# Weight-buffer guard for the third chunk of the second block's first projection, and the order of the matmuls of the two chunks before it

A Trainium2 kernel in raw Bass, reviewed for correctness before it was run.

## The reference

~~~python
import jax, jax.numpy as jnp
from jax import lax
import numpy as np
import math
D_MODEL = 1024
BATCH = 1
SEQ = 512
DEPTH = 2
N_A_LAYERS = DEPTH // 2
N_B_LAYERS = DEPTH - N_A_LAYERS
EPS = 1e-6
CHUNK = 128
A_WIDTH = 2 * D_MODEL
A_GROUP_WIDTH = 256
A_GROUPS = A_WIDTH // A_GROUP_WIDTH
HEAD_DIM = 128
DILATED_GROUPS = ((128, 1), (512, 4), (2048, 16))
N_GROUPS = len(DILATED_GROUPS)
Q_HEADS_PER_GROUP = D_MODEL // HEAD_DIM
KV_HEADS_PER_GROUP = 2
Q_PER_KV = Q_HEADS_PER_GROUP // KV_HEADS_PER_GROUP
N_Q_HEADS = N_GROUPS * Q_HEADS_PER_GROUP
N_KV_HEADS = N_GROUPS * KV_HEADS_PER_GROUP
B_WIDTH = Q_HEADS_PER_GROUP * HEAD_DIM
BAND = 128
def rms_norm(x, g):
    xf = x.astype(jnp.float32)
    y = xf * lax.rsqrt(jnp.mean(xf * xf, axis=-1, keepdims=True) + EPS)
    return (y * g.astype(jnp.float32)).astype(x.dtype)
def ada_mod(c, w, b, n):
    h = jax.nn.silu(c) @ w + b
    return jnp.split(h[:, None, :], n, axis=-1)
def alibi_slopes():
    h = jnp.arange(1, N_Q_HEADS + 1, dtype=jnp.float32)
    return jnp.exp2(-8.0 * h / N_Q_HEADS)
def to_dilated(t, d):
    b, s = t.shape[:2]
    rest = t.shape[2:]
    span = d * BAND
    sp = -(-s // span) * span
    t = jnp.pad(t, [(0, 0), (0, sp - s)] + [(0, 0)] * len(rest))
    t = t.reshape((b, sp // d, d) + rest)
    t = jnp.swapaxes(t, 1, 2)
    return t.reshape((b, d, sp // span, BAND) + rest)
def from_dilated(t, s):
    b, d, nb = t.shape[:3]
    rest = t.shape[4:]
    t = t.reshape((b, d, nb * BAND) + rest)
    t = jnp.swapaxes(t, 1, 2)
    return t.reshape((b, nb * BAND * d) + rest)[:, :s]
def band_keys(t):
    prev = jnp.pad(t[:, :, :-1], [(0, 0), (0, 0), (1, 0)] + [(0, 0)] * 3)
    return jnp.concatenate([prev, t], axis=3)
def gmlp_layer(x, c, ada_w, ada_b, norm_g, w_in, sgu_g, w_s, b_s, w_out):
    bsz, s, _ = x.shape
    shift, scale, gate = ada_mod(c, ada_w, ada_b, 3)
    h = rms_norm(x, norm_g) * (1 + scale) + shift
    u, v, z = jnp.split(h @ w_in, 3, axis=-1)
    u = jax.nn.gelu(u)
    v = rms_norm(jax.nn.gelu(v), sgu_g)
    v = v.reshape(bsz, s // CHUNK, CHUNK, A_GROUPS, A_GROUP_WIDTH)
    w_causal = jnp.tril(w_s)
    mixed = jnp.einsum('gts,bcsge->bctge', w_causal, v) + b_s.T[None, None, :, :, None]
    y = u * mixed.reshape(bsz, s, A_WIDTH) * jax.nn.silu(z)
    return x + gate * (y @ w_out)
def shared_kv(x, c, ada_w, ada_b, norm_g, w_kv, k_norm_g):
    bsz, s, _ = x.shape
    shift, scale = ada_mod(c, ada_w, ada_b, 2)
    h = rms_norm(x, norm_g) * (1 + scale) + shift
    k, v = jnp.split(h @ w_kv, 2, axis=-1)
    k = rms_norm(k.reshape(bsz, s, N_KV_HEADS, HEAD_DIM), k_norm_g)
    v = v.reshape(bsz, s, N_KV_HEADS, HEAD_DIM)
    groups = []
    for g, (window, d) in enumerate(DILATED_GROUPS):
        hs = slice(g * KV_HEADS_PER_GROUP, (g + 1) * KV_HEADS_PER_GROUP)
        groups.append((band_keys(to_dilated(k[:, :, hs], d)),
                       band_keys(to_dilated(v[:, :, hs], d))))
    return groups
def dilated_group_attn(q, kb, vb, slopes, window, d):
    s = q.shape[1]
    ql = to_dilated(q, d)
    bsz, _, nb = ql.shape[:3]
    ql = ql.reshape(bsz, d, nb, BAND, KV_HEADS_PER_GROUP, Q_PER_KV, HEAD_DIM)
    sc = jnp.einsum('brnikgh,brnjkh->brnkgij', ql, kb, preferred_element_type=jnp.float32)
    i = jnp.arange(BAND)[:, None]
    j = jnp.arange(2 * BAND)[None, :]
    dq = BAND + i - j
    key_idx = (jnp.arange(nb)[:, None, None] - 1) * BAND + j
    valid = (dq >= 0) & (dq <= window // d) & (key_idx >= 0)
    bias = -slopes.astype(jnp.float32).reshape(KV_HEADS_PER_GROUP, Q_PER_KV)[:, :, None, None] \
        * (d * dq).astype(jnp.float32)
    sc = jnp.where(valid[:, None, None], sc + bias, -jnp.inf)
    m = jnp.max(sc, axis=-1, keepdims=True)
    p = jnp.exp(sc - m)
    l = jnp.sum(p, axis=-1, keepdims=True)
    o = jnp.einsum('brnkgij,brnjkh->brnikgh', p / l, vb.astype(jnp.float32))
    lse = jnp.moveaxis((m + jnp.log(l))[..., 0], -1, 3)
    o = from_dilated(o.reshape(bsz, d, nb, BAND, Q_HEADS_PER_GROUP, HEAD_DIM), s)
    lse = from_dilated(lse.reshape(bsz, d, nb, BAND, Q_HEADS_PER_GROUP), s)
    return o, lse
def dilated_layer(x, c, kv_groups, ada_w, ada_b, norm_g, w_in, q_norm_g, w_out):
    bsz, s, _ = x.shape
    shift, scale, gate = ada_mod(c, ada_w, ada_b, 3)
    h = rms_norm(x, norm_g) * (1 + scale) + shift
    qz = h @ w_in
    q = qz[..., :N_Q_HEADS * HEAD_DIM].reshape(bsz, s, N_Q_HEADS, HEAD_DIM)
    z = qz[..., N_Q_HEADS * HEAD_DIM:]
    q = rms_norm(q, q_norm_g) * (HEAD_DIM ** -0.5)
    slopes = alibi_slopes()
    outs, lses = [], []
    for g, (window, d) in enumerate(DILATED_GROUPS):
        hs = slice(g * Q_HEADS_PER_GROUP, (g + 1) * Q_HEADS_PER_GROUP)
        kb, vb = kv_groups[g]
        o, lse = dilated_group_attn(q[:, :, hs], kb, vb, slopes[hs], window, d)
        outs.append(o)
        lses.append(lse)
    alpha = jax.nn.softmax(jnp.stack(lses), axis=0)
    o = jnp.sum(alpha[..., None] * jnp.stack(outs), axis=0).astype(x.dtype)
    y = o.reshape(bsz, s, B_WIDTH) * jax.nn.silu(z)
    return x + gate * (y @ w_out)
def first_inputs(seed: int = 0) -> dict:
    key = jax.random.key(seed)
    ks = jax.random.split(key, 24)
    nrm = lambda k, shape, sc: jax.random.normal(k, shape, jnp.float32) * sc
    D = D_MODEL
    return {
        "x": nrm(ks[0], (BATCH, SEQ, D), 1.0),
        "c": nrm(ks[1], (BATCH, D), 1.0),
        "a_ada_w": nrm(ks[2], (N_A_LAYERS, D, 3 * D), 0.5 * D ** -0.5),
        "a_ada_b": nrm(ks[3], (N_A_LAYERS, 3 * D), 0.01),
        "a_norm_g": 1.0 + nrm(ks[4], (N_A_LAYERS, D), 0.05),
        "a_w_in": nrm(ks[5], (N_A_LAYERS, D, 3 * A_WIDTH), D ** -0.5),
        "a_sgu_g": 1.0 + nrm(ks[6], (N_A_LAYERS, A_WIDTH), 0.05),
        "a_w_spatial": nrm(ks[7], (N_A_LAYERS, A_GROUPS, CHUNK, CHUNK), 0.5 * CHUNK ** -0.5),
        "a_b_spatial": 1.0 + nrm(ks[8], (N_A_LAYERS, A_GROUPS, CHUNK), 0.01),
        "a_w_out": nrm(ks[9], (N_A_LAYERS, A_WIDTH, D), A_WIDTH ** -0.5),
        "kv_ada_w": nrm(ks[10], (D, 2 * D), 0.5 * D ** -0.5),
        "kv_ada_b": nrm(ks[11], (2 * D,), 0.01),
        "kv_norm_g": 1.0 + nrm(ks[12], (D,), 0.05),
        "w_kv": nrm(ks[13], (D, 2 * N_KV_HEADS * HEAD_DIM), D ** -0.5),
        "k_norm_g": 1.0 + nrm(ks[14], (HEAD_DIM,), 0.05),
        "b_ada_w": nrm(ks[15], (N_B_LAYERS, D, 3 * D), 0.5 * D ** -0.5),
        "b_ada_b": nrm(ks[16], (N_B_LAYERS, 3 * D), 0.01),
        "b_norm_g": 1.0 + nrm(ks[17], (N_B_LAYERS, D), 0.05),
        "b_w_in": nrm(ks[18], (N_B_LAYERS, D, N_Q_HEADS * HEAD_DIM + B_WIDTH), D ** -0.5),
        "b_q_norm_g": 1.0 + nrm(ks[19], (N_B_LAYERS, HEAD_DIM), 0.05),
        "b_w_out": nrm(ks[20], (N_B_LAYERS, B_WIDTH, D), B_WIDTH ** -0.5),
    }
def first_block(x, c, a_ada_w, a_ada_b, a_norm_g, a_w_in, a_sgu_g, a_w_spatial, a_b_spatial,
              a_w_out, kv_ada_w, kv_ada_b, kv_norm_g, w_kv, k_norm_g, b_ada_w, b_ada_b,
              b_norm_g, b_w_in, b_q_norm_g, b_w_out):
    kv_groups = None
    for layer in range(DEPTH):
        if layer < N_A_LAYERS:
            x = gmlp_layer(x, c, a_ada_w[layer], a_ada_b[layer], a_norm_g[layer], a_w_in[layer],
                           a_sgu_g[layer], a_w_spatial[layer], a_b_spatial[layer], a_w_out[layer])
        else:
            if layer == N_A_LAYERS:
                kv_groups = shared_kv(x, c, kv_ada_w, kv_ada_b, kv_norm_g, w_kv, k_norm_g)
            lb = layer - N_A_LAYERS
            x = dilated_layer(x, c, kv_groups, b_ada_w[lb], b_ada_b[lb], b_norm_g[lb], b_w_in[lb],
                              b_q_norm_g[lb], b_w_out[lb])
    return x
DEPTH_2 = 1
HEAD_DIM_2 = 64
FOX_HEADS = 8
DIFF_HEADS = 4
FOX_WIDTH = FOX_HEADS * HEAD_DIM_2
DIFF_WIDTH = DIFF_HEADS * 2 * HEAD_DIM_2
MIX_WIDTH = FOX_WIDTH + DIFF_WIDTH
IN_WIDTH = 3 * FOX_WIDTH + FOX_HEADS + 3 * DIFF_WIDTH
D_FF = ((8 * D_MODEL // 3 + 255) // 256) * 256
BLOCK_Q = 128
def _rms(x, g):
    xf = x.astype(jnp.float32)
    y = xf * lax.rsqrt(jnp.mean(xf * xf, axis=-1, keepdims=True) + EPS)
    return (y * g.astype(jnp.float32)).astype(x.dtype)
def _to_blocks(t):
    b, h, s = t.shape[:3]
    nb = s // BLOCK_Q
    t = t.reshape((b, h, nb, BLOCK_Q) + t.shape[3:])
    return jnp.moveaxis(t, 2, 0)
def _from_blocks(t):
    nb, b, h, bq, d = t.shape
    return jnp.moveaxis(t, 0, 2).reshape(b, h, nb * bq, d)
def _fox_attention(q, k, v, log_f):
    s_len = q.shape[2]
    scale = 1.0 / math.sqrt(q.shape[-1])
    cum = jnp.cumsum(log_f, axis=-1)
    key_pos = jnp.arange(s_len)
    starts = jnp.arange(s_len // BLOCK_Q) * BLOCK_Q
    def one_block(args):
        qi, ci, st = args
        s = jnp.einsum('bhqd,bhkd->bhqk', qi, k, preferred_element_type=jnp.float32) * scale
        s = s + ci[..., :, None] - cum[..., None, :]
        qpos = st + jnp.arange(BLOCK_Q)
        mask = key_pos[None, :] <= qpos[:, None]
        p = jax.nn.softmax(jnp.where(mask, s, -jnp.inf), axis=-1)
        return jnp.einsum('bhqk,bhkd->bhqd', p.astype(v.dtype), v)
    out = lax.map(one_block, (_to_blocks(q), _to_blocks(cum), starts))
    return _from_blocks(out)
def _diff_attention(q1, q2, k1, k2, v, lam, slopes):
    s_len = q1.shape[2]
    scale = 1.0 / math.sqrt(q1.shape[-1])
    key_pos = jnp.arange(s_len)
    starts = jnp.arange(s_len // BLOCK_Q) * BLOCK_Q
    def one_block(args):
        q1i, q2i, st = args
        qpos = st + jnp.arange(BLOCK_Q)
        dist = (qpos[:, None] - key_pos[None, :]).astype(jnp.float32)
        alibi = -slopes[:, None, None] * dist
        mask = dist >= 0
        s1 = jnp.einsum('bhqd,bhkd->bhqk', q1i, k1, preferred_element_type=jnp.float32) * scale + alibi
        s2 = jnp.einsum('bhqd,bhkd->bhqk', q2i, k2, preferred_element_type=jnp.float32) * scale + alibi
        p = (jax.nn.softmax(jnp.where(mask, s1, -jnp.inf), axis=-1)
             - lam * jax.nn.softmax(jnp.where(mask, s2, -jnp.inf), axis=-1))
        return jnp.einsum('bhqk,bhkd->bhqd', p.astype(v.dtype), v)
    out = lax.map(one_block, (_to_blocks(q1), _to_blocks(q2), starts))
    return _from_blocks(out)
def _modulate(x, g, shift, scale):
    return _rms(x, g) * (1.0 + scale[:, None, :]) + shift[:, None, :]
def second_inputs(seed: int = 0) -> dict:
    key = jax.random.key(seed)
    ks = jax.random.split(key, 20)
    f32 = jnp.float32
    nrm = lambda k, shape, s: jax.random.normal(k, shape, f32) * s
    d = D_MODEL
    return {
        "x": nrm(ks[0], (BATCH, SEQ, d), 1.0),
        "c": nrm(ks[1], (BATCH, d), 1.0),
        "ln1_g": 1.0 + nrm(ks[2], (DEPTH_2, d), 0.02),
        "ln2_g": 1.0 + nrm(ks[3], (DEPTH_2, d), 0.02),
        "w_ada": nrm(ks[4], (DEPTH_2, d, 6 * d), 0.5 * d ** -0.5),
        "b_ada": nrm(ks[5], (DEPTH_2, 6 * d), 0.02),
        "w_in": nrm(ks[6], (DEPTH_2, d, IN_WIDTH), d ** -0.5),
        "b_f": 1.5 + nrm(ks[7], (DEPTH_2, FOX_HEADS), 0.1),
        "fox_qk_g": 1.0 + nrm(ks[8], (DEPTH_2, 2, HEAD_DIM_2), 0.02),
        "diff_qk_g": 1.0 + nrm(ks[9], (DEPTH_2, 2, HEAD_DIM_2), 0.02),
        "diff_lam": nrm(ks[10], (DEPTH_2, 4, HEAD_DIM_2), 0.1),
        "diff_norm_g": 1.0 + nrm(ks[11], (DEPTH_2, 2 * HEAD_DIM_2), 0.02),
        "w_out": nrm(ks[12], (DEPTH_2, MIX_WIDTH, d), MIX_WIDTH ** -0.5),
        "w_gate": nrm(ks[13], (DEPTH_2, d, D_FF), d ** -0.5),
        "w_up": nrm(ks[14], (DEPTH_2, d, D_FF), d ** -0.5),
        "w_down": nrm(ks[15], (DEPTH_2, D_FF, d), D_FF ** -0.5),
    }
def second_block(x, c, ln1_g, ln2_g, w_ada, b_ada, w_in, b_f, fox_qk_g, diff_qk_g,
              diff_lam, diff_norm_g, w_out, w_gate, w_up, w_down):
    b, s, d = x.shape
    cond = jax.nn.silu(c)
    slopes = 2.0 ** (-8.0 * jnp.arange(1, DIFF_HEADS + 1, dtype=jnp.float32) / DIFF_HEADS)
    splits = np.cumsum([FOX_WIDTH, FOX_WIDTH, FOX_WIDTH, FOX_HEADS,
                        DIFF_WIDTH, DIFF_WIDTH]).tolist()
    for l in range(DEPTH_2):
        mod = cond @ w_ada[l] + b_ada[l]
        sh1, sc1, g1, sh2, sc2, g2 = jnp.split(mod, 6, axis=-1)
        h = _modulate(x, ln1_g[l], sh1, sc1)
        u = h @ w_in[l]
        fq, fk, fv, fg, dq, dk, dv = jnp.split(u, splits, axis=-1)
        heads = lambda t, n, hd: t.reshape(b, s, n, hd).transpose(0, 2, 1, 3)
        fq = _rms(heads(fq, FOX_HEADS, HEAD_DIM_2), fox_qk_g[l, 0])
        fk = _rms(heads(fk, FOX_HEADS, HEAD_DIM_2), fox_qk_g[l, 1])
        fv = heads(fv, FOX_HEADS, HEAD_DIM_2)
        log_f = jax.nn.log_sigmoid(fg.astype(jnp.float32) + b_f[l].astype(jnp.float32))
        log_f = log_f.transpose(0, 2, 1)
        fox_out = _fox_attention(fq, fk, fv, log_f)
        dq = dq.reshape(b, s, DIFF_HEADS, 2, HEAD_DIM_2).transpose(0, 2, 3, 1, 4)
        dk = dk.reshape(b, s, DIFF_HEADS, 2, HEAD_DIM_2).transpose(0, 2, 3, 1, 4)
        dq = _rms(dq, diff_qk_g[l, 0])
        dk = _rms(dk, diff_qk_g[l, 1])
        dv = heads(dv, DIFF_HEADS, 2 * HEAD_DIM_2)
        lam_init = 0.8 - 0.6 * math.exp(-0.3 * l)
        lv = diff_lam[l].astype(jnp.float32)
        lam = jnp.exp(jnp.sum(lv[0] * lv[1])) - jnp.exp(jnp.sum(lv[2] * lv[3])) + lam_init
        diff_out = _diff_attention(dq[:, :, 0], dq[:, :, 1], dk[:, :, 0], dk[:, :, 1], dv, lam, slopes)
        diff_out = _rms(diff_out, diff_norm_g[l]) * (1.0 - lam_init)
        mixed = jnp.concatenate([
            fox_out.transpose(0, 2, 1, 3).reshape(b, s, FOX_WIDTH),
            diff_out.transpose(0, 2, 1, 3).reshape(b, s, DIFF_WIDTH)], axis=-1)
        x = x + g1[:, None, :] * (mixed @ w_out[l])
        h2 = _modulate(x, ln2_g[l], sh2, sc2)
        y = (jax.nn.silu(h2 @ w_gate[l]) * (h2 @ w_up[l])) @ w_down[l]
        x = x + g2[:, None, :] * y
    return x
def setup_inputs(seed=0):
    out = dict(first_inputs(seed))
    for name, value in second_inputs(seed + 1).items():
        if name != "x":
            out[name + "_2"] = value
    return out
def reference(
    x, c, a_ada_w, a_ada_b, a_norm_g, a_w_in, a_sgu_g, a_w_spatial, a_b_spatial, a_w_out,
    kv_ada_w, kv_ada_b, kv_norm_g, w_kv, k_norm_g, b_ada_w, b_ada_b, b_norm_g, b_w_in,
    b_q_norm_g, b_w_out, c_2, ln1_g_2, ln2_g_2, w_ada_2, b_ada_2, w_in_2, b_f_2, fox_qk_g_2,
    diff_qk_g_2, diff_lam_2, diff_norm_g_2, w_out_2, w_gate_2, w_up_2, w_down_2,
):
    x = first_block(
        x, c, a_ada_w, a_ada_b, a_norm_g, a_w_in, a_sgu_g, a_w_spatial, a_b_spatial, a_w_out,
        kv_ada_w, kv_ada_b, kv_norm_g, w_kv, k_norm_g, b_ada_w, b_ada_b, b_norm_g, b_w_in,
        b_q_norm_g, b_w_out,
    )
    return second_block(
        x, c_2, ln1_g_2, ln2_g_2, w_ada_2, b_ada_2, w_in_2, b_f_2, fox_qk_g_2, diff_qk_g_2,
        diff_lam_2, diff_norm_g_2, w_out_2, w_gate_2, w_up_2, w_down_2,
    )
_drawn_inputs = setup_inputs
def setup_inputs(seed=0):
    import zlib
    import numpy as np
    out = dict(_drawn_inputs(seed))
    spreads = {}
    factors = {'a_ada_b': 8.0,
     'a_norm_g': 4.894,
     'a_sgu_g': 8.0,
     'a_b_spatial': 8.0,
     'kv_ada_b': 8.0,
     'kv_norm_g': 8.0,
     'k_norm_g': 8.0,
     'b_ada_b': 8.0,
     'b_norm_g': 8.0,
     'b_q_norm_g': 8.0,
     'ln1_g_2': 42.424,
     'ln2_g_2': 42.761,
     'b_f_2': 192.487,
     'fox_qk_g_2': 59.235,
     'diff_qk_g_2': 64.0,
     'diff_lam_2': 3.196,
     'diff_norm_g_2': 200.0}
    for name, (base, spread) in spreads.items():
        noise = np.random.default_rng([zlib.crc32(name.encode()), seed]).standard_normal(out[name].shape)
        drawn = base * np.exp(spread * noise) if base else spread * noise
        out[name] = __import__('jax').numpy.asarray(drawn.astype(out[name].dtype))
    for name, factor in factors.items():
        out[name] = (out[name] * factor).astype(out[name].dtype)
    return out
~~~

## The kernel before

This version failed with a data race:

~~~text
RaceCondition: Single-core race (core 0)
WRITE(wv_hi0_63) without proper synchronization with prior op READ(w_hi0_59) which is PE instruction #3786, but this WRITE is only synchronized with PE instructions through #3782.
Prior Instruction I-9821 :  PE Matmult out=[dt.float32@acc1_set:[[512, 128], [1, 512]]] in=[dt.float32r@h_lo_51_set:[[4096, 128], [1, 512]], dt.float32r@w_hi0_59_set+128:[[2048, 128], [1, 128]]] start_tensor_calc=False stop_tensor_calc=False tile_size=(128, 128) tile_position=(0, 0) 
Current Instruction I-2045 : ACT Activation wait:S[mm_done]>=117 out=[dt.float32r@wv_hi0_63_set:[[2048, 128], [1, 2048]]] in=[dt.float32@w_raw0_52_set:[[2048, 128], [1, 2048]], 0, 1, 0] func=ActivationFunctionType.Copy  update:S[hi_done]++1
~~~

Parts that the change does not touch are left out, as marked.

~~~python
import math
import numpy as np
import concourse.bass as bass
from concourse import mybir
from concourse.alu_op_type import AluOpType as ALU
F32 = mybir.dt.float32
F32R = mybir.dt.float32r
ACT = mybir.ActivationFunctionType
AX = mybir.AxisListType.X
P = 128
TOK = 512
TB = TOK // P
DM = 1024
KT = DM // P
EPS = 1e-6
AW = 2 * DM
AT = AW // P
GROUPS = 8
QH = DM // P
NKV = 6
SLOPES_B = [2.0 ** (-8.0 * h / 24) for h in range(1, 25)]
SLOPES_D = [2.0 ** (-8.0 * h / 4) for h in range(1, 5)]
FF_GROUPS = ((0, 8, 4), (8, 8, 0), (16, 6, 0))
FF_MOST = 8
APART = 88
LAM_INIT = 0.8 - 0.6 * math.exp(0.0)
FAR = 1e30
W_V = 0
W_UZ = W_V + 8
W_OUTA = W_UZ + 16
W_KV = W_OUTA + 8
W_B = W_KV + 6
W_OUTB = W_B + 16
# ... lines 34 to 36 left out
W_DOWN = [W_GU1 + FF_GROUPS[0][2] + 4 * g for g in range(3)]
FAST = []
ROWS = [("whole", w) for w in range(W_GU1 + FF_GROUPS[0][2])]
# ... lines 40 to 44 left out
W_END = len(ROWS)
FAST_OF = [[i for i, entry in enumerate(FAST) if entry[0] == g] for g in range(3)]
ROW_OF = {entry: n for n, entry in enumerate(ROWS)}
B11, T2, P1, B21, T3, B22, T4 = range(7)
PLAIN = {B11: 0, B22: 2, B21: 3}
USED_BY = {B11: 1, T2: 6, P1: 5, B21: 2, T3: 7, B22: 3, T4: 4}
# ... lines 51 to 73 left out
PRODUCT_AT, PART_AT = product_counts(), part_counts()
MOD_COLUMNS = [("a", KT * e + kt) for kt in range(KT) for e in range(2)]
MOD_COLUMNS += [("kv", j) for j in range(16)] + [("b", j) for j in range(24)] + [("a", 16 + j) for j in range(8)]
MOD_COLUMNS += [("2", j) for j in range(48)]
NMOD = len(MOD_COLUMNS)
FIRST_MODS = 2 * KT
UP = 6
SHIFT_A, SCALE_A = 0, 1
SHIFT_KV, SCALE_KV = 16, 24
SHIFT_B, SCALE_B, GATE_B, GATE_A = 32, 40, 48, 56
SHIFT_1, SCALE_1, GATE_1, SHIFT_2, SCALE_2, GATE_2 = 64, 72, 80, 88, 96, 104
C2_UNIT = 64 - FIRST_MODS
UNITS_V, UNITS_UZ, UNITS_OUT = 4, 2, 4
FIRST_UZ_UNIT = 8 * UNITS_V
FIRST_OUT_UNIT = FIRST_UZ_UNIT + AT * UNITS_UZ
G_A, G_KV, G_B, G_LN1, G_LN2, G_SGU = 0, 8, 16, 24, 32, 40
G_K, G_QB, G_DN, G_FQ, G_FK, G_DQ, G_DK = 56, 57, 58, 59, 60, 61, 62
NVEC = 63
# ... lines 92 to 109 left out
K_ID, K_TRI, K_DIST = 0, P, 2 * P
K_MASK = K_DIST + TOK
K_SLOPE = K_MASK + P
NCONST = K_SLOPE + 24
def program(nc, d):
# ... lines 115 to 125 left out
    KB = 1024
# ... lines 127 to 172 left out
    T = [tmp0 + 2 * KB * s for s in range(9)]
# ... lines 174 to 234 left out
    cum_dram = nc.dram_tensor("cum_rows", (8, TOK), F32, kind="Internal").ap()
# ... lines 236 to 276 left out
    G = [nc.alloc_psum_tensor(f"acc{n}", [P, TOK], F32) for n in range(4)]
    T0 = nc.alloc_psum_tensor("turn0", [P, TOK], F32)
    T1 = nc.alloc_psum_tensor("turn1", [P, TOK], F32)
    NB = nc.alloc_psum_tensor("norm", [P, TOK], F32)
    AD = nc.alloc_psum_tensor("ada", [P, TOK], F32)
    FIRST_KV = (G[2], G[3], T0, T1)
    X_BANK, Y_BANK, Z_BANK = (T0, T1), (NB, AD), (G[0], G[2])
    FIRST_V = ((G[0], T0, G[1], T1), (G[2], AD, G[3], NB))
    def sem(name):
        return nc.alloc_semaphore(name)
# ... lines 287 to 345 left out
    V_CHUNKS = (*range(2, 8), *range(W_KV + 1, W_B, 2), *(W_Q2 + 3 * t + 2 for t in range(4)))
# ... lines 347 to 362 left out
    FORMS = ((0, 0), (1, 1), (0, 1), (1, 0))
# ... lines 364 to 371 left out
    TURNS = [[(0, P), (1, 0), (1, P), (2, 0)], [(2, P), (3, 0), (3, P)]]
# ... lines 373 to 377 left out
    with block:
        @block.sync
        def _(sp):
            weights, ada_weights = d["weights"], d["ada"]
            def load(u, par, used=2048):
                src = weights[bass.ds(2 * u + par, 1), :, 0:used].rearrange("a p n -> p (a n)")
                sp.lower_ap_dma(src)
                ge(sp, lo_done, 2 * u + par - 3)
                sp.dma_start(w_raw[par][:, 0:used], src).then_inc(w_loaded[par], 16)
            def ada_row(k):
                src = ada_weights[bass.ds(k, 1), :, :].rearrange("a p n -> p (a n)")
# ... lines 389 to 483 left out
            def tail_load(n):
# ... lines 485 to 489 left out
                else:
                    sp.wait_ge(part_lo_done, PART_AT[before, B22])
                sp.dma_start(w_raw[n % 2][:, 0:used], src).then_inc(w_loaded[n % 2], 16)
            for n in range(W_GU1 + 6, W_END):
                tail_load(n)
# ... lines 495 to 543 left out
        def _(act):
            eps_col = eps_tile[:, :]
            def to_hi(u, par, used=2048):
                act.wait_ge(w_loaded[par], 16 * u)
                if not (isinstance(u, int) and 2 * u + par == 2):
                    act.wait_ge(mm_done, 4 * u + 2 * par - 2)
                nc.scalar.activation(weights_at(u, par)[0][:, 0:used], w_raw[par][:, 0:used], ACT.Copy).then_inc(hi_done, 1)
            def rstd_start(k, total, count, whole=False):
                act.wait_ge(sum_done, k + 1)
# ... lines 553 to 560 left out
            def square(src, hi, full, bias=0.0):
                nc.scalar.activation(hi[:, :], src[:, :], ACT.Square, bias=bias)
                nc.scalar.activation(full[:, :], src[:, :], ACT.Square, bias=bias).then_inc(qsq_ready, 1)
            def h_round(e, shift, dilate, kts=range(KT), h=h_hi):
                for kt in kts:
                    act.wait_ge(hx_done, 8 * e + kt + 1)
# ... lines 567 to 569 left out
            def shift_row(i, n):
                act.wait_ge(bias_done, i + 1)
                nc.scalar.activation(sh_row[:, 0:n * P], AD[0:2, 0:n * P], ACT.Copy).then_inc(sh_row_out, 1)
            def x_round(i, m, dilate=False):
                act.wait_ge(gs_done, (1, 3, 4)[i])
                if dilate:
                    nc.scalar.activation(four(h_hi[:, m, :]), dilated(x[:, m, :]), ACT.Identity, scale=gscale[:, m:m + 1]).then_inc(xghi_done, 1)
                else:
                    nc.scalar.activation(xg_hi[:, m, :], x[:, m, :], ACT.Identity, scale=gscale[:, m:m + 1]).then_inc(xghi_done, 1)
# ... lines 579 to 591 left out
            for kt in range(KT):
# ... lines 593 to 598 left out
                act.wait_ge(hx_done, kt + 1)
                nc.scalar.activation(h_hi[:, kt, :], h_full[:, kt, :], ACT.Copy).then_inc(hhi_done, 1)
            def v_chunk(u, par, first=False):
                n = 2 * u + par - W_V
# ... lines 603 to 618 left out
            v_chunk(0, 0, True)
            to_hi(1, 1)
            v_chunk(0, 1, True)
            act.wait_ge(c2_loaded, 16)
            nc.scalar.activation(csil[1][:, :], csil[1][:, :], ACT.Silu).then_inc(csil_ready, 1)
            to_hi(2, 0)
            v_chunk(1, 0)
            v_chunk(1, 1)
            for u in range(2, W_UZ // 2):
                for par in range(2):
                    to_hi(*next_chunk(u, par))
                    v_chunk(u, par)
            act.preload_act_table_set("natural_log_exp_and_others")
# ... lines 632 to 639 left out
            def uz_pair(u):
                j = 2 * u - W_UZ
                for par in range(2):
                    to_hi(*next_chunk(u, par))
                    act.wait_ge(mm_done, 4 * u + 2 * par + 1)
                    ge(act, uz_done, j + par - 1)
# ... lines 646 to 649 left out
                    act.wait_ge(y_done, j + par + 1)
                    nc.scalar.activation(y_hi[:, j + par, :], mixed[par][:, :], ACT.Copy).then_inc(yhi_done, 1)
            uz_pair(W_UZ // 2)
            with act.Fori(W_UZ // 2 + 1, W_OUTA // 2) as u:
# ... lines 654 to 657 left out
            for m in range(KT):
                to_hi(*divmod(W_OUTA + m + 1, 2))
                if m == KT - 1:
                    to_hi(W_KV // 2, 1)
                square_x(1, m, 2 * (W_OUTA + m) - 14, sq_a)
                x_round(0, m, True)
# ... lines 664 to 666 left out
            h_round(1, SHIFT_KV, True, range(4, KT), hk_hi)
            to_hi(W_KV // 2 + 1, 0)
            act.wait_ge(bias_ready, 1)
            for half in range(2):
                act.wait_ge(acc_freed, 2 * W_KV - 15 + half)
                square(pre[half], sq_hi_k[half], sq[half], w_shift[:, half:half + 1])
                if half == 0:
                    to_hi(W_KV // 2 + 1, 1)
            rstd_start(N_K, NB[:, :], P, True)
            rstd_start(N_K + 1, NB[:, :], P)
            for c in range(1, NKV // 2):
                u = W_KV // 2 + c
                for par in range(2):
                    tiles = (4 * c + 2 * par - 4, 4 * c + 2 * par - 3)
                    if (c, par) != (1, 0):
                        to_hi(*next_chunk(u, par))
                    if par == 0:
                        act.wait_ge(mm_done, 4 * u + 1)
# ... lines 685 to 693 left out
            def head(n, p, mho, attend, project):
# ... lines 695 to 698 left out
                def z_start():
# ... lines 700 to 702 left out
                    if not (isinstance(n, int) and n < 3):
                        act.wait_ge(head_out, n - 2)
                    nc.scalar.activation(z_b[1 - p][:, :], G[1][:, :], ACT.Copy).then_inc(z_freed, 1)
                def exps(c):
                    act.wait_ge(max_done, 4 * m + c + 1)
# ... lines 708 to 715 left out
                def turn_copy(m, c):
                    act.wait_ge(turn_done, 4 * m + c + 1)
                    ge(act, pv_done, 4 * m + c - 1)
                    width = P * len(TURNS[c])
                    nc.scalar.activation(p_t[c % 2][:, 0:width], (T0, T1)[c % 2][:, 0:width], ACT.Copy).then_inc(pt_act, 1)
                def squares(mi):
                    act.wait_ge(mm_done, 2 * w0 + mi + 1)
# ... lines 723 to 731 left out
                if project:
                    to_hi(u0, 1)
                else:
                    to_hi(*divmod(W_OUTB + 1, 2))
                if attend:
                    exps(2)
# ... lines 738 to 745 left out
                if project:
                    squares(1)
                    rstd_start(k + 1, NB[:, :], P)
                    to_hi(u0 + 1, 0)
                    squares(2)
                if attend:
                    for c in range(2 if project else 4):
                        turn_copy(m, c)
                if project:
                    rstd_start(k + 2, NB[:, :], P)
            def out_round(n, p, mho):
                act.wait_ge(head_out, n - 1)
                nc.scalar.activation(yb_hi[:, mho + 4 * p, :], yb[:, :], ACT.Copy).then_inc(ybhi_done, 1)
            head(0, 0, None, False, True)
            head(1, 1, None, True, True)
            head(2, 0, 0, True, True)
            with act.Fori(2, QH // 2) as i:
                head(2 * i - 1, 1, i - 2, True, True)
                head(2 * i, 0, i - 1, True, True)
            head(QH - 1, 1, QH // 2 - 2, True, True)
            head(QH, 0, QH // 2 - 1, True, False)
            out_round(QH + 1, 1, QH // 2 - 1)
            for c in range(4):
                if c < 3:
                    to_hi(*divmod(W_OUTB + c + 2, 2))
                else:
                    act.wait_ge(wf_zeroed, 1)
                    act.wait_ge(small_loaded, 64)
                    nc.scalar.activation(wf_two[:, :, 0:8], wf_raw[:, :, :], ACT.Copy).then_inc(wfhi_done, 1)
                for m in (2 * c, 2 * c + 1):
                    if m == KT - 1:
                        u, par = divmod(W_Q2 + 1, 2)
                        act.wait_ge(w_loaded[par], 16 * u)
                        act.wait_ge(mm_done, 4 * u + 2 * par - 2)
                        nc.scalar.activation(weights_at(u, par)[0][:, 0:1024], w_raw[par][:, 0:1024], ACT.Copy).then_inc(gate_hi_half, 1)
                    square_x(2, m, 2 * W_OUTB - 15 + m)
                    if m == KT - 1:
                        nc.scalar.activation(weights_at(u, par)[0][:, 1024:2048], w_raw[par][:, 1024:2048], ACT.Copy).then_inc(hi_done, 1)
                    x_round(1, m)
            rstd_start(N_X2, NB[:, :], DM, True)
            h_round(3, SHIFT_1, False, range(KT))
            act.wait_ge(bias_ready, 2)
            act.wait_ge(acc_freed, 2 * W_Q2 - 15)
            square(pre[2], sq_hi_2, sq[0], w_shift[:, 0:1])
            def head_square(mi, bank):
                k = norm2(0, mi)
                act.wait_ge(mm_done, 2 * W_Q2 + mi + 1)
                act.wait_ge(sum_done, k)
                square(bank, sq_hi_2, sq[0])
            u, par = divmod(W_Q2 + 2, 2)
            act.wait_ge(w_loaded[par], 16 * u)
            act.wait_ge(mm_done, 2 * W_Q2 + 1)
            nc.scalar.activation(wv_hi[par][:, :], w_raw[par][:, :], ACT.Copy).then_inc(hi_done, 1)
            act.wait_ge(fgate_dve, 7)
            nc.scalar.activation(gate_abs[:, :], gate_x[:, :], ACT.Abs, bias=gate_bias[:, :]).then_inc(fgate_act, 1)
            act.wait_ge(fgate_act, 1)
            nc.scalar.activation(gate_exp[:, :], gate_abs[:, :], ACT.Exp, scale=-1.0).then_inc(fgate_act, 1)
            rstd_start(norm2(0, 0), NB[:, :], 64, True)
            head_square(1, G[1])
            act.preload_act_table_set("natural_log")
            act.wait_ge(fgate_act, 2)
            nc.scalar.activation(gate_ln[:, :], gate_exp[:, :], ACT.Ln, bias=ones[0:8, 0:1]).then_inc(fgate_act, 1)
            act.preload_act_table_set("natural_log_exp_and_others")
            def turn2_copy(n):
                act.wait_ge(turn2_done, n + 1)
                width = (UNITS2[n % 12][1] + 1) * P
                nc.scalar.activation(pt_2[n % 3][:, 0:width], T0[:, 0:width], ACT.Copy).then_inc(pt2_done, 1)
            def fox_round(a):
                act.wait_ge(pv2_done, 12 * a + 12)
                nc.scalar.activation(m_hi[:, a, :], AD[:, :], ACT.Copy).then_inc(mhi_done, 1)
            def diff_square(a):
                k = norm_d(a)
                act.wait_ge(pv2_done, 12 * a + 10)
                act.wait_ge(sum_done, k)
                square(T1, sq_hi_2, sq[0])
            def diff_round(a):
                act.wait_ge(rstd_done, norm_d(a) + 1)
                nc.scalar.activation(m_hi[:, 4 + a, :], d_out[:, :], ACT.Copy).then_inc(mhi_done, 1)
            def spread_load():
                act.wait_ge(cum_stored, 16)
                for kind in range(2):
                    rows = cum_dram.rearrange("(a k) t -> k a t", k=2)[kind]
                    act.dma_start(c_rows[kind][:, :, :], rows.partition_broadcast(P)).then_inc(c_row_loaded, 16)
            rstd_start(norm2(0, 1), NB[:, :], 64)
            act.wait_ge(fgate_dve, 10)
            act.dma_start(cum_dram, cum[:, :]).then_inc(cum_stored, 16)
            head_square(2, G[2])
            spread_load()
            to_hi(*divmod(W_Q2 + 3, 2))
            rstd_start(norm2(0, 2), NB[:, :], 64)
            head_square(3, G[3])
            rstd_start(norm2(0, 3), NB[:, :], 64)
            for t in range(1, 5):
                w0 = W_Q2 + 3 * t
                a = t - 1
                project = t < 4
                for u in range(12):
                    n = 12 * a + u
# ... lines 844 to 847 left out
                    if project and u == 8:
                        to_hi(*divmod(w0 + 3, 2))
                    kind, qb = UNITS2[u]
                    width = (qb + 1) * P
# ... lines 852 to 861 left out
                    if t == 4 and u == 5:
                        to_hi(*divmod(W_OUT2 + 1, 2))
                    if project and u in (1, 3, 5, 7):
                        k = norm2(t, u // 2)
# ... lines 866 to 868 left out
                    if project and u == 1:
                        to_hi(*divmod(w0 + 1, 2))
                    if a >= 1 and u == (0 if project else 1):
                        rstd_start(norm_d(a - 1), NB[:, :], P)
                    if project and u in (2, 4, 6, 8):
                        rstd_start(norm2(t, u // 2 - 1), NB[:, :], 64)
                    if project and u == 4:
                        to_hi(*divmod(w0 + 2, 2))
            turn2_copy(46)
            diff_square(3)
# ... lines 879 to 882 left out
            for c in range(4):
                if c < 3:
                    to_hi(*divmod(W_OUT2 + c + 2, 2))
                for m in (2 * c, 2 * c + 1):
                    if m == KT - 1:
                        to_hi(W_GU1 // 2, 1)
                    square_x(3, m, 2 * W_OUT2 - 15 + m)
                    x_round(2, m)
            rstd_start(N_X3, NB[:, :], DM, True)
            for kt in range(KT):
                act.wait_ge(hx_done, 8 * 4 + kt + 1)
                src, shift = hx[kt % 2][:, :], mods[:, SHIFT_2 + kt:SHIFT_2 + kt + 1]
                nc.scalar.activation(h_hi[:, kt, :], src, ACT.Identity, bias=shift).then_inc(hhi_done, 1)
                nc.scalar.activation(f_full[:, kt, :], src, ACT.Identity, bias=shift).then_inc(full_done, 1)
                if kt == 2:
                    shift_row(2, 2)
            act.preload_act_table_set("silu_and_others")
            def tail_hi(w, used=2048):
                n, par = ROW_OF["whole", w], w % 2
                act.wait_ge(w_loaded[par], 16 * (n // 2))
                if w in W_DOWN:
                    act.wait_ge(product_done, PRODUCT_AT[FAST_OF[W_DOWN.index(w)][-1], 2])
# ... lines 905 to 909 left out
                if w in W_DOWN:
                    done = used // 2
                    nc.scalar.activation(w_hi[par][:, 0:done], w_raw[par][:, 0:done], ACT.Copy).then_inc(down_hi_half, 1)
                nc.scalar.activation(w_hi[par][:, done:used], w_raw[par][:, done:used], ACT.Copy).then_inc(hi_done, 1)
            def gu_round(q, f):
                act.wait_ge(gu_done, q + 1)
                nc.scalar.activation(gu_hi[:, f, :], gu[q % 2][:, :], ACT.Copy).then_inc(guhi_done, 1)
            def whole_silu(f):
                w = W_GU1 + f
# ... lines 919 to 921 left out
            def form_round(n):
                k, t = FORMS[n]
                act.wait_ge(form_done, (3, 1, 2, 4)[n])
                nc.scalar.activation(quarter(f_hi, k, t), quarter(f_full, k, t), ACT.Copy).then_inc(form_hi_done, 1)
            def part_round(i, j):
                group, f, n = FAST[i]
                if j in PLAIN:
                    act.wait_ge(w_loaded[n % 2], 16 * (n // 2))
                else:
                    act.wait_ge(part_made, 3 * i + {P1: 1, T3: 1, T2: 2, T4: 3}[j])
                if i == FAST_OF[group][0]:
                    act.wait_ge(mm_done, 2 * W_DOWN[group] - (2 if j < 4 else 0))
                else:
                    act.wait_ge(product_done, PRODUCT_AT[i - 1, USED_BY[j]])
                nc.scalar.activation(slot_of(fast_hi, j), part_full(i, j), ACT.Copy).then_inc(part_hi_done, 1)
            def half_1_copy(i):
                act.wait_ge(product_done, PRODUCT_AT[i, 1])
                ge(act, gate_first_done, i - 1)
                nc.scalar.activation(half_1[i % 2][:, :], X_BANK[i % 2][:, 0:256], ACT.Copy).then_inc(half_1_out, 1)
            def half_2_copy(i):
                act.wait_ge(product_done, PRODUCT_AT[i, 6])
                ge(act, up_first_done, i - 1)
                nc.scalar.activation(half_2[i % 2][:, :], X_BANK[i % 2][:, 0:256], ACT.Copy).then_inc(half_2_out, 1)
            def half_5_copy(i):
                act.wait_ge(product_done, PRODUCT_AT[i, 5])
                ge(act, up_second_done, i - 1)
                nc.scalar.activation(half_5[i % 2][:, :], Y_BANK[i % 2][:, 0:256], ACT.Copy).then_inc(half_5_out, 1)
            def half_3_copy(i):
                act.wait_ge(product_done, PRODUCT_AT[i, 7])
                nc.scalar.activation(half_3[i % 2][:, :], X_BANK[i % 2][:, 0:256], ACT.Copy).then_inc(half_3_out, 1)
            def first_silu(i):
                act.wait_ge(gate_first_done, i + 1)
# ... lines 954 to 1009 left out
        def _(dve):
# ... lines 1011 to 1014 left out
            def to_lo(u, par, used=2048):
                dve.wait_ge(hi_done, 2 * u + par - 1)
                ge(dve, lo_done, 2 * u + par - 2)
                hi, lo = weights_at(u, par)
                nc.vector.tensor_tensor(lo[:, 0:used], w_raw[par][:, 0:used], f32(hi[:, 0:used]), ALU.subtract).then_inc(lo_done, 1)
            def to_lo_half(u, par, half):
                dve.wait_ge(hi_done, 2 * u + par - 1)
                dve.wait_ge(lo_done, 2 * u + par - 2)
                part = slice(1024 * half, 1024 * half + 1024)
# ... lines 1024 to 1071 left out
            def x_norm(k, e, first):
# ... lines 1073 to 1081 left out
                dve.wait_ge(rstd_done, k + 1)
            def h_rest(e, kt, shift, dilate, h=(h_hi, h_lo)):
                dve.wait_ge(hhi_done, 8 * e + kt + 1)
                src, hi, lo = hx[kt % 2][:, :], f32(h[0][:, kt, :]), h[1][:, kt, :]
                if dilate:
                    src, hi, lo = dilated(src), four(hi), four(lo)
                stt(lo, src, mods[:, shift + kt:shift + kt + 1], hi, ALU.add, ALU.subtract).then_inc(hlo_done, 1)
            def h_split(e, shift, dilate, h=(h_hi, h_lo), full=False):
                h_scale(e, 1)
                h_rest(e, 0, shift, dilate, h)
# ... lines 1092 to 1158 left out
            for kt in range(KT):
                dve.wait_ge(hhi_done, kt + 1)
                nc.vector.tensor_tensor(h_lo[:, kt, :], h_full[:, kt, :], f32(h_hi[:, kt, :]), ALU.subtract).then_inc(hlo_done, 1)
            ada_v_units(0, 0)
            to_lo(1, 1)
# ... lines 1164 to 1471 left out
            nc.vector.tensor_tensor(lo[:, 0:1024], w_raw[par][:, 0:1024], f32(hi[:, 0:1024]), ALU.subtract)
            dve.wait_ge(hi_done, 2 * u + par - 1)
            nc.vector.tensor_tensor(lo[:, 1024:2048], w_raw[par][:, 1024:2048], f32(hi[:, 1024:2048]), ALU.subtract).then_inc(lo_done, 1)
            x_rest(1, KT - 1)
            x_norm(N_X2, 3, 1)
# ... lines 1477 to 1665 left out
            def tail_lo(w, used=2048):
                par, done = w % 2, 0
                if w in W_DOWN:
                    done = used // 2
                    dve.wait_ge(down_hi_half, W_DOWN.index(w) + 1)
                    nc.vector.tensor_tensor(w_lo[par][:, 0:done], w_raw[par][:, 0:done], f32(w_hi[par][:, 0:done]), ALU.subtract)\
                        .then_inc(down_lo_half, 1)
                dve.wait_ge(hi_done, w - 1)
                nc.vector.tensor_tensor(w_lo[par][:, done:used], w_raw[par][:, done:used], f32(w_hi[par][:, done:used]), ALU.subtract)\
                    .then_inc(lo_done, 1)
# ... lines 1676 to 1688 left out
            def two_sums(i):
                n = FAST[i][2]
                dve.wait_ge(w_loaded[n % 2], 16 * (n // 2))
                if i > 0:
                    dve.wait_ge(part_lo_done, PART_AT[i - 1, T3])
# ... lines 1694 to 1800 left out
        def _(pe):
            def mm(out, lhsT, rhs, start, stop):
                return nc.tensor.matmul(out, lhsT, rhs, start=start, stop=stop)
            def split(out, parts, n, pieces):
# ... lines 1805 to 1809 left out
                return last
            def columns(out, par, half, kts, hi, lo_kt, pieces=None):
                n = 256 if kts <= KT else P
                wh = w_hi[par][:, 0:kts * n].rearrange("p (k n) -> p k n", k=kts)
# ... lines 1814 to 1819 left out
                return last
            def h_lo_of(kt):
                return h_lo[:, kt, :]
            def rows(out, par, t, lo, n, pieces=range(KT), h=(h_hi, h_lo), w=(wv_hi, wv_lo)):
                wh = w[0][par][:, :].rearrange("p (k n) -> p k n", k=KT)
                wl = w[1][par][:, :].rearrange("p (k n) -> p k n", k=KT)
                s = slice(P * t, P * t + P)
                return split(out, lambda kt: (h[0][:, kt, s], h[1][:, kt, s], wh[:, kt, lo:lo + n], wl[:, kt, lo:lo + n]), KT, pieces)
            def chunk_ready(u, par):
                pe.wait_ge(lo_done, 2 * u + par - 1)
            def h_ready(e, kt):
                pe.wait_ge(hlo_done, 8 * e + kt + 1)
            def add_squares(k, norm, sq=sq):
# ... lines 1833 to 1934 left out
            def uz_pair(u):
                jj = 2 * u - W_UZ
                for par in range(2):
# ... lines 1938 to 1943 left out
                    for half in range(2):
                        columns(G[2 * par + half][:, :], par, half, KT, h_hi, h_lo_of).then_inc(mm_done, 1)
                    pe.wait_ge(v_staged, j + 1)
                    ge(pe, mix_freed, j - 1)
# ... lines 1948 to 1976 left out
            for c in range(NKV // 2):
# ... lines 1978 to 1980 left out
                else:
# ... lines 1982 to 1985 left out
                    for half in range(2):
# ... lines 1987 to 1996 left out
                        if (c, half) == (2, 1):
                            k_squares(2, 0)
                        columns(G[half][:, :], 0, half, KT, hk_hi, hk_lo_of, range(split_at, KT)).then_inc(mm_done, 1)
                if c == 0:
                    chunk_ready(w // 2, 1)
                    for kt in range(KT):
                        h_ready(1, kt)
                        for t in range(TB):
                            last = rows(FIRST_KV[t][:, 0:256], 1, t, 0, 256, (kt,), (hk_hi, hk_lo))
# ... lines 2006 to 2020 left out
            def head(n, p, attend, project, prior):
# ... lines 2022 to 2025 left out
                def piece(mi):
# ... lines 2027 to 2041 left out
                    for i, kts in enumerate(parts):
                        if first and mi == 0:
                            for kt in kts:
                                h_ready(2, kt)
                        last = columns(G[mi % 2][:, :], mi // 2, mi % 2, KT, h_hi, h_lo_of, kts)
                        if mi > 0 and i == len(parts) - 2:
                            squares(mi - 1)
# ... lines 2049 to 2133 left out
            def early_output(half, kts, heads):
                chunk_ready(*divmod(W_OUTB, 2))
                if half == 0:
                    pe.wait_ge(acc_freed, 2 * W_OUTB - 17)
                else:
                    pe.wait_ge(z_freed, QH)
                pe.wait_ge(yblo_done, heads)
                columns(G[half][:, :], W_OUTB % 2, half, KT, yb_hi, yb_lo_of, kts)
            head(0, 0, False, True, False)
            head(1, 1, True, True, False)
            head(2, 0, True, True, True)
            with pe.Fori(2, QH // 2) as i:
                head(2 * i - 1, 1, True, True, True)
                head(2 * i, 0, True, True, True)
            head(QH - 1, 1, True, True, True)
            head(QH, 0, True, False, True)
            values(QH - 1, 1, 2)
            values(QH - 1, 1, 3)
            def output(w0, hi, lo_kt, lo_made, rest, early, between=None):
                late = tuple(kt for kt in range(KT) if kt not in early)
                for c, kts in ((1, early), *((0, (kt,)) for kt in rest), (1, late), (2, range(KT)), (3, range(KT))):
                    w = w0 + c
                    if between and c == 1 and kts is early:
                        pe.wait_ge(lo_half_done, 1)
                    else:
                        chunk_ready(*divmod(w, 2))
                    if c == 0:
                        pe.wait_ge(lo_made, KT - len(rest) + rest.index(kts[0]) + 1)
                    for half in range(2):
                        if c >= 2:
                            pe.wait_ge(acc_freed, 2 * w + half - 19)
                        if between and c == 1 and kts is early and half == 0:
                            columns(G[2 * (w % 2) + half][:, :], w % 2, half, KT, hi, lo_kt, kts[:2])
                            between()
                            chunk_ready(*divmod(w, 2))
                            last = columns(G[2 * (w % 2) + half][:, :], w % 2, half, KT, hi, lo_kt, kts[2:])
                        else:
                            last = columns(G[2 * (w % 2) + half][:, :], w % 2, half, KT, hi, lo_kt, kts)
                        if kts is not early and KT - 1 in kts:
                            last.then_inc(mm_done, 1)
            pe.wait_ge(s_freed, 4 * QH)
            output(W_OUTB, yb_hi, yb_lo_of, yblo_done, (7,), (0, 4))
            raw_chunk(1, W_Q2, 1, xg_hi, xg_lo_of, 2 * W_Q2 - 17, 2, N_X2)
            def head_squares(k, lhs):
                sum_squares(k, k - N_2 + 31, lhs, sq_hi_2, sq_lo_2)
            pe.wait_ge(half_ready, 2)
            pe.wait_ge(acc_freed, 2 * W_Q2 - 16)
            pe.wait_ge(lo_done, W_Q2)
            for kt in range(KT):
                h_ready(3, kt)
                for mi in (1, 2):
                    last = columns(G[mi][:, :], (W_Q2 + mi // 2) % 2, mi % 2, KT, h_hi, h_lo_of, (kt,))
                    if kt == KT - 1:
                        last.then_inc(mm_done, 1)
            head_squares(norm2(0, 0), half_r)
            def score2(a, kind, qb, e, lo):
                half, width = slice(64 * e, 64 * e + 64), (qb + 1) * P
                return mm(G[2 + e][:, lo:lo + width], qk[a % 2][kind][half, P * qb:P * qb + P], qk[a % 2][kind + 1][half, 0:width], True, True)
            def scores2(n):
                a, u = divmod(n, 12)
                kind, qb = UNITS2[u]
                if kind == 1 or (kind == 0 and qb < 2):
                    return
                before, first = s_reads(u)
                for e in range(2):
                    if 16 * a + before + e >= 2:
                        pe.wait_ge(s2_freed, 16 * a + before + e - 1)
                    if qb < 2:
                        score2(a, 0, qb, e, 256)
                    else:
                        score = score2(a, kind, qb, e, 0)
                        if kind == 0 or e == 1:
                            score.then_inc(qk2_done, 1)
                if qb < 2:
                    for e in range(2):
                        score = score2(a, 2, qb, e, 0)
                    score.then_inc(qk2_done, 3)
            def turn2(n):
                pe.wait_ge(p2_ready, n + 1)
                ge(pe, pt2_done, n)
                for b in range(UNITS2[n % 12][1] + 1):
                    turned = nc.tensor.transpose(T0[:, P * b:P * b + P], s_2[n % 3][:, 0, P * b:P * b + P], ident)
                turned.then_inc(turn2_done, 1)
            def values2(n):
                a, u = divmod(n, 12)
                kind, qb = UNITS2[u]
                if kind == 0:
                    return
                pe.wait_ge(pt2_done, n + 1)
                if u == 2:
                    ge(pe, mlo_done, 2 * a - 1)
                if u == 0:
                    pe.wait_ge(acc_freed, 2 * (W_Q2 + 3 * a) - 10)
                    if a > 0:
                        pe.wait_ge(diff_freed, a)
                q = slice(P * qb, P * qb + P)
                for b in range(qb + 1):
                    s = slice(P * b, P * b + P)
                    if kind == 2:
# ... lines 2233 to 2240 left out
            for kt in range(KT):
                last = columns(G[3][:, :], (W_Q2 + 1) % 2, 1, KT, h_hi, h_lo_of, (kt,))
                if kt == 5:
                    head_squares(norm2(0, 1), half_r)
# ... lines 2245 to 2258 left out
            def early_out2(u, second=False):
# ... lines 2260 to 2268 left out
                pe.wait_ge(mlo_done, {2: 5, 6: 6}.get(kt, 4))
                columns(G[half][:, :], W_OUT2 % 2, half, KT, m_hi, m_lo_of, (kt,))
            for t in range(1, 5):
                w0 = W_Q2 + 3 * t
                a = t - 1
                project = t < 4
                for u in range(12):
# ... lines 2276 to 2291 left out
                    if project:
# ... lines 2293 to 2298 left out
                        for part in range(2):
                            if mi < 4:
                                kt0 = 4 * (u % 2) + 2 * part
                                last = columns(G[mi % 2][:, :], par, mi % 2, KT, h_hi, h_lo_of, (kt0, kt0 + 1))
                            else:
                                last = rows(G[mi % 2][:, 256 * (u % 2):256 * (u % 2) + 256], par, u - 8, 0, 256, range(4 * part, 4 * part + 4))
# ... lines 2305 to 2328 left out
            for kt in range(KT):
                h_ready(4, kt)
                for half in range(2):
                    last = columns(G[2 + half][:, :], 1, half, KT, h_hi, h_lo_of, (kt,))
                    if kt == KT - 1:
                        last.then_inc(mm_done, 1)
                if kt == 0:
                    shift_turn(2, 2)
            for f in range(2, FF_GROUPS[0][2]):
                w = W_GU1 + f
                chunk_ready(*divmod(w, 2))
                for half in range(2):
                    if f == 2:
                        pe.wait_ge(acc_freed, 2 * w + half - 19)
                    else:
                        pe.wait_ge(gu_done, f - 1)
                    columns(G[2 * (w % 2) + half][:, :], w % 2, half, KT, h_hi, h_lo_of).then_inc(mm_done, 1)
            def product(i, j, out, h, k, t, start, stop):
                pe.wait_ge(part_lo_done, PART_AT[i, j])
# ... lines 2348 to 2358 left out
            def fast_1(i):
                ge(pe, silu_second, i - 1)
                product(i, B11, x_bank(i), (h_hi, h_lo), 0, 0, True, True)
            def fast_2(i):
                if i >= 2:
                    pe.wait_ge(gate_first_done, i - 1)
                product(i, B21, Z_BANK[i % 2][:, 0:256], (h_hi, h_lo), 1, 0, True, True)
            def fast_3(i):
                pe.wait_ge(half_5_out, i + 1)
                pe.wait_ge(form_lo_done, 4)
                product(i, B22, y_bank(i), (f_hi, f_lo), 1, 0, False, True)
            def fast_4(i):
                pe.wait_ge(half_3_out, i + 1)
                product(i, T4, x_bank(i), (h_hi, h_lo), 1, 1, False, True)
            def fast_5(i):
                ge(pe, up_first_done, i - 1)
# ... lines 2375 to 2385 left out
            for group, (first, count, whole) in enumerate(FF_GROUPS):
# ... lines 2387 to 2408 left out
                for c in range(4):
# ... lines 2410 to 2424 left out
                    else:
                        chunk_ready(*divmod(w, 2))
                        for half in range(2):
                            if c > 1:
                                pe.wait_ge(acc_freed, 2 * w + half - 25)
                            columns(G[2 * (w % 2) + half][:, :], w % 2, half, count, gu_hi, gu_lo_of).then_inc(mm_done, 1)
INPUTS = ["c", "c_2", "a_b_spatial", "diff_lam_2", "b_f_2"]
def layout(inputs):
# ... lines 2433 to 2495 left out
def kernel(**inputs):
# ... lines 2497 to 2500 left out
    d = {n[3:]: nc.dram_tensor(n, a.shape, mybir.dt.from_np(a.dtype), kind="ExternalInput").ap() for n, a in arrays.items()}
    d["out"] = nc.dram_tensor("out", (P, KT, TOK), F32, kind="ExternalOutput").ap()
# ... lines 2503 to 2506 left out
~~~

## The change

The hi part of chunk `W_Q2 + 2` is now produced by the ordinary `to_hi`, with its standard wait on `mm_done`, instead of a hand-written copy with a smaller count. Because that copy now waits for the second half of chunk `W_Q2`, the tensor engine is given an explicit order that finishes this half sooner. The first six k-tiles of piece 1 go first, a few k-tiles of piece 2 fill the time while h tiles 6 and 7 are being made, and the rest of piece 2 follows.

~~~diff
--- before.py
+++ after.py
@@ -791,12 +791,9 @@
                 k = norm2(0, mi)
                 act.wait_ge(mm_done, 2 * W_Q2 + mi + 1)
                 act.wait_ge(sum_done, k)
                 square(bank, sq_hi_2, sq[0])
-            u, par = divmod(W_Q2 + 2, 2)
-            act.wait_ge(w_loaded[par], 16 * u)
-            act.wait_ge(mm_done, 2 * W_Q2 + 1)
-            nc.scalar.activation(wv_hi[par][:, :], w_raw[par][:, :], ACT.Copy).then_inc(hi_done, 1)
+            to_hi(*divmod(W_Q2 + 2, 2))
             act.wait_ge(fgate_dve, 7)
             nc.scalar.activation(gate_abs[:, :], gate_x[:, :], ACT.Abs, bias=gate_bias[:, :]).then_inc(fgate_act, 1)
             act.wait_ge(fgate_act, 1)
             nc.scalar.activation(gate_exp[:, :], gate_abs[:, :], ACT.Exp, scale=-1.0).then_inc(fgate_act, 1)
@@ -2178,14 +2175,15 @@
                 sum_squares(k, k - N_2 + 31, lhs, sq_hi_2, sq_lo_2)
             pe.wait_ge(half_ready, 2)
             pe.wait_ge(acc_freed, 2 * W_Q2 - 16)
             pe.wait_ge(lo_done, W_Q2)
-            for kt in range(KT):
-                h_ready(3, kt)
-                for mi in (1, 2):
-                    last = columns(G[mi][:, :], (W_Q2 + mi // 2) % 2, mi % 2, KT, h_hi, h_lo_of, (kt,))
-                    if kt == KT - 1:
-                        last.then_inc(mm_done, 1)
+            order = [(1, kt) for kt in range(6)] + [(2, 0), (2, 1), (1, 6), (2, 2), (1, 7)] + [(2, kt) for kt in range(3, KT)]
+            for mi, kt in order:
+                if mi == 1:
+                    h_ready(3, kt)
+                last = columns(G[mi][:, :], (W_Q2 + mi // 2) % 2, mi % 2, KT, h_hi, h_lo_of, (kt,))
+                if kt == KT - 1:
+                    last.then_inc(mm_done, 1)
             head_squares(norm2(0, 0), half_r)
             def score2(a, kind, qb, e, lo):
                 half, width = slice(64 * e, 64 * e + 64), (qb + 1) * P
                 return mm(G[2 + e][:, lo:lo + width], qk[a % 2][kind][half, P * qb:P * qb + P], qk[a % 2][kind + 1][half, 0:width], True, True)
~~~

## The check

The check is the build for the chip, then a run in the instruction-level simulator with its race detector on. The run must end, and the outputs must be finite and agree with the reference within bounds. The ways it can end:

A. it passes
B. a data race: two accesses to the same memory (SBUF, PSUM or DRAM) that nothing orders, a PSUM bank conflict among them
C. a semaphore race: a wait that different increments can meet, or an increment or clear that is not ordered with a wait and can change what the wait sees
D. deadlock or hang: instructions wait on each other for ever, whether the build finds the cycle, the simulator stops, or the run times out
E. NaN or inf turns up in an output or on the way
F. wrong values: finite, but they differ from the reference by more than the check allows
G. a read of memory that was never written or still holds another tile's data, or an access out of bounds
H. the build refuses the kernel: no space, an operand or instruction that the hardware rules do not allow, or a check of the builder such as low-precision accumulation
I. the chip stops the program with an error

## The review, before the run

**Numbers.** The old wait was `mm_done>=117`, written as `2 * W_Q2 + 1`, so `W_Q2` is 58. Chunk 58 is parity 0, chunk 59 is parity 1, and chunk 60 is parity 0 and listed in `V_CHUNKS`. Each chunk adds two to `mm_done`: 116 after chunk 57, 117 after the raw half of chunk 58, 118 after piece 1, 119 after piece 2.

**The reported race.** Piece 1 reads `w_hi[0]`, whose bytes `wv_hi[0]` shares. `to_hi(30, 0)` waits `4 * u + 2 * par - 2` = 118. In the new order, `(1, 7)` is the last read of chunk 58, and its last matmul adds the increment from 117 to 118. The Trainium skill's TensorE page says matmuls start and complete in program order, so 118 covers every earlier read. `weights_at(30, 0)[0]` should be `wv_hi[0]`, and `w_loaded[0] >= 480` is unchanged.

**The lo twin.** `to_lo` for chunk 60 writes the parity-0 lo buffer. It waits `hi_done >= 59`, which ACT gives only after 118, so the lo reads of piece 1 are ordered as well.

**Increment order.** The list has `(1, 7)` before `(2, 7)`, and both pass `if kt == KT - 1`. That gives two increments, as before. `head_square(1, G[1])` waits 118 and `head_square(2, G[2])` waits 119; each still names a finished bank.

**What 118 no longer implies.** Formerly 118 also meant that piece 2 had done k-tiles 0 to 6. Now k-tiles 3 to 7 of piece 2 are pending. They read `w_hi[1]`, `w_lo[1]` and h, and write `G[2]`. The next parity-1 chunk, 61, waits 120 in `to_hi`. The visible waits on 118 touch `G[1]` or the parity-0 buffers only.

**h readiness.** `h_ready` runs only for `mi == 1`. Every `(2, kt)` follows its `(1, kt)`: `(2, 0)` and `(2, 1)` come after `(1, 5)`, `(2, 2)` after `(1, 6)`, and `(2, 3)` onward after `(1, 7)`. All eight tiles appear once per piece.

**Weights and banks at entry.** `lo_done >= 58` makes chunk 59 ready, which also covers 58. `acc_freed >= 100` still precedes the first write of both banks.

**PSUM accumulation.** `G[1]` and `G[2]` are separate banks, and each keeps k order 0 to 7. The skill's PSUM page confines a first matmul's clear to its own bank, so the interleaving cannot wipe the other sum. The arithmetic per bank is unchanged.

**Deadlock, the least trusted place.** ACT now stops for 118, which needs `hlo_done >= 32`. DVE must therefore finish `h_rest(3, 7)` before it waits in `to_lo` for chunk 60. Those DVE lines are not shown.

ACT reaches `to_hi` only after `h_round(3, ...)` over all eight tiles and `acc_freed >= 101`. Since `hx` has two slots, `h_scale` for tile 7 must follow `h_rest` of tile 5. Only rests 6 and 7 could still be outstanding, and the `h_split` structure should issue them before any weight split. ACT's h rounding precedes the new wait, and nothing in PE's reordered list waits for chunk 60. A cycle would require a weight split wedged inside the h split.

**Names.** `order` is new; the removed `u, par` are not used by visible later ACT code before reassignment. `divmod` returns ints, but 2 * u + par is 60 and not 2, so the `isinstance` branch does not skip the wait. No new memory, shape or dtype appears.

**Remaining doubt.** The earlier run stopped at this write, so later code in this version has no demonstrated run. A fault there would most likely be another synchronisation error.

Chances: A 0.84, B 0.06, C 0.01, D 0.04, E 0.01, F 0.02, G 0.01, H 0.01, I 0.00.

Forecast: A.

## The result

The version passed the check. It also gave the right result on a Trainium2 chip.

## Why

The old failure is pinned by its message. The write to `wv_hi0_63` carried the wait `S[mm_done]>=117` and was ordered with PE only through #3782, while the matmul into `acc1`, PE #3786, reads `w_hi0_59` at offset 128. The two names share bytes, since the detector reports them as one conflict. The old wait was `2 * W_Q2 + 1`, so `W_Q2` is 58 and the copy was for chunk 60, which is u = 30, par = 0. The reported read, with `h_lo_51` at its start, `w_hi0` plus 128 and `acc1`, fits k-tile 0 of piece 1, the second half of chunk 58. A count of 117 is reached before that piece begins.

**The new guard.** `to_hi(*divmod(W_Q2 + 2, 2))` reaches `act.wait_ge(mm_done, 4 * u + 2 * par - 2)`, which is 118. The `isinstance` test skips this wait only for chunk 2. The load wait is `16 * u` = 480 in both versions.

**What 118 means.** In `order`, `(1, 7)` is the eleventh entry. It comes before `(2, 7)`, and both satisfy `if kt == KT - 1`. So 118 is piece 1 complete and 119 is piece 2 complete. The Trainium skill's TensorE page says matmuls start and complete in program order, so 118 covers every earlier read of `w_hi[0]`. Had the list placed `(2, 7)` before `(1, 7)`, the count would reach 118 with piece 1 unfinished. The same race would return (not run). `head_square(1, G[1])` also waits 118, but it stands behind `rstd_start(norm2(0, 0), NB[:, :], 64, True)`, whose `sum_done` wait appears to be met by the PE call `head_squares(norm2(0, 0), half_r)` after the whole list, so that wait would still cover its read (the body of `sum_squares` is left out above).

**The lo buffer.** If chunk 60's split goes through `to_lo(30, 0)`, it waits `hi_done` at 59, which ACT gives only after 118. The matmul reads of the parity-0 lo buffer are then ordered through the same wait.

**What stays in flight after 118.** Piece 2 still has k-tiles 3 to 7 to do, five entries instead of one in the old loop. They read the parity-1 weights and write `G[2]`. `to_hi` for chunk 61 waits 120 (4 · 30 + 2 − 2), and `head_square(2, G[2])` waits 119. Neither leans on 118.

**The h tiles.** Only piece 1 calls `h_ready(3, kt)`, which waits `hlo_done` at 25 to 32. Every `(2, kt)` stands after its `(1, kt)`. Listing `(2, 6)` before `(1, 6)` would have let PE read a tile without its wait (not run).

**Sums.** `G[1]` and `G[2]` are separate PSUM tensors of one bank each, and both keep k order 0 to 7. Interleaving changes neither the order of additions nor the start flags of either sum.

**No cycle.** In ACT's order, `h_round(3, SHIFT_1, False, range(KT))` stands before the new `to_hi`. In PE's order, all h waits of the list stand before the increments to 118 and 119, and no entry waits for chunk 60. ACT waits for PE, PE waits for DVE's `hlo_done`, and those tiles need ACT work already issued. The DVE order here is left out above; the run ended, which settles that it does not wedge.

**Not settled.** Both edits were made together. In the old loop the increment to 118 also came from piece 1, so the wait alone would appear to cure this race. The new order then serves to reach 118 earlier. Neither edit was run alone, and no timing is shown.

## On a chip

The simulator and its race detector check declared orderings under their own timing, which leaves chip timing and chip arithmetic open in general. Here the version also gave the right result on a Trainium2 chip, as the reported result states. That is a correct output under the timing it met there, and no skill page extends it further.

## The review in hindsight

The forecast was right. The deciding step was tying the count to an event: "`(1, 7)` is the last read of chunk 58, and its last matmul adds the increment from 117 to 118". The review then asked the opposite question, under "What 118 no longer implies", and found that the reordered tail of piece 2 reads the parity-1 weights and h, and writes `G[2]`. That is where a reorder could have broken another waiter.

The deadlock paragraph reasoned from the two `hx` slots and the `h_split` structure towards DVE lines that are left out. It named this as the least trusted place, and the finished run closes it.

One small omission: "Formerly 118 also meant that piece 2 had done k-tiles 0 to 6" implies that the old order also gave 118 at the end of piece 1, but the review did not draw the consequence. The larger wait and the reorder do different jobs, the first for the race and the second for how soon the wait is met.

## What to carry to other kernels

When a wait on a shared counter guards a buffer overwrite, work out which instruction brings the counter to that value, and check that this instruction is the last read of the buffer or completes after it, including reads under another tensor name for the same bytes. When instructions are reordered around such increments, recheck which event each value now names, and what else used to be finished by then. Check as well that every operand's readiness wait still precedes its first use in the new order.
